# A change to a kernel

A Trainium2 kernel in Tile for eight cores. Each change is traced through the code before it is run; then its result is given, and at the end why.

## The inputs

From the reference program:

~~~python
D_MODEL = 2048
BATCH = 1
SEQ = 256
DEPTH = 1
GDN_HEADS = 8
GDN_DK = D_MODEL // 16
GDN_DV = D_MODEL // GDN_HEADS
GDN_QK = GDN_HEADS * GDN_DK
GDN_V = GDN_HEADS * GDN_DV
CONV_WIDTH = 4
RET_HEADS = 8
RET_DK = D_MODEL // 16
RET_DV = D_MODEL // RET_HEADS
RET_QK = RET_HEADS * RET_DK
RET_V = RET_HEADS * RET_DV
ROPE_BASE = 10000.0
CHUNK = 64
D_FF = ((8 * D_MODEL // 3 + 255) // 256) * 256
EPS = 1e-6
IN_SPLITS = (2 * GDN_QK + GDN_V, GDN_V, GDN_HEADS, GDN_HEADS,
             RET_QK, RET_QK, RET_V, RET_V, D_MODEL, D_MODEL)
N_IN = sum(IN_SPLITS)
kernel_name = "hybrid_gdn_retention_gated_merge"
_drawn_inputs = setup_float32
def setup_float32(seed: int = 0) -> dict:
    key = jax.random.key(0)
    ks = jax.random.split(key, 16)
    f32 = jnp.float32
    x = jax.random.normal(ks[0], (BATCH, SEQ, D_MODEL), f32)
    norm1_w = 1.0 + 0.02 * jax.random.normal(ks[1], (DEPTH, D_MODEL), f32)
    w_in = jax.random.normal(ks[2], (DEPTH, D_MODEL, N_IN), f32) * D_MODEL ** -0.5
    conv_w = jax.random.normal(ks[3], (DEPTH, CONV_WIDTH, 2 * GDN_QK + GDN_V), f32) * CONV_WIDTH ** -0.5
    a_log = jnp.log(jax.random.uniform(ks[4], (DEPTH, GDN_HEADS), f32, 1.0, 16.0))
    dt = jnp.exp(jax.random.uniform(ks[5], (DEPTH, GDN_HEADS), f32, float(np.log(1e-3)), float(np.log(1e-1))))
    dt_bias = dt + jnp.log(-jnp.expm1(-dt))
    gdn_norm_w = 1.0 + 0.02 * jax.random.normal(ks[6], (DEPTH, GDN_DV), f32)
    ret_norm_w = 1.0 + 0.02 * jax.random.normal(ks[7], (DEPTH, RET_V), f32)
    w_out = jax.random.normal(ks[8], (DEPTH, D_MODEL, D_MODEL), f32) * D_MODEL ** -0.5
    norm2_w = 1.0 + 0.02 * jax.random.normal(ks[9], (DEPTH, D_MODEL), f32)
    w_gate = jax.random.normal(ks[10], (DEPTH, D_MODEL, D_FF), f32) * D_MODEL ** -0.5
    w_up = jax.random.normal(ks[11], (DEPTH, D_MODEL, D_FF), f32) * D_MODEL ** -0.5
    w_down = jax.random.normal(ks[12], (DEPTH, D_FF, D_MODEL), f32) * D_FF ** -0.5
    norm_f_w = 1.0 + 0.02 * jax.random.normal(ks[13], (D_MODEL,), f32)
    return {"x": x, "norm1_w": norm1_w, "w_in": w_in, "conv_w": conv_w, "a_log": a_log,
            "dt_bias": dt_bias, "gdn_norm_w": gdn_norm_w, "ret_norm_w": ret_norm_w,
            "w_out": w_out, "norm2_w": norm2_w, "w_gate": w_gate, "w_up": w_up,
            "w_down": w_down, "norm_f_w": norm_f_w}
def setup_float32(seed=0):
    import zlib
    import numpy as np
    out = dict(_drawn_inputs(seed))
    spreads = {}
    factors = {'norm1_w': 3.097,
     'gdn_norm_w': 26.863,
     'ret_norm_w': 26.787,
     'norm2_w': 12.971,
     'norm_f_w': 7.703}
    for name, (base, spread) in spreads.items():
        noise = np.random.default_rng([zlib.crc32(name.encode()), seed]).standard_normal(out[name].shape)
        drawn = base * np.exp(spread * noise) if base else spread * noise
        out[name] = __import__('jax').numpy.asarray(drawn.astype(out[name].dtype))
    for name, factor in factors.items():
        out[name] = (out[name] * factor).astype(out[name].dtype)
    return out
def setup_inputs():
    return {k: jnp.asarray(v).astype(jnp.bfloat16) for k, v in setup_float32(0).items()}
~~~

## The kernel

This version passes the check below. Parts that the changes do not touch are left out, as marked.

~~~python
import heapq
from collections import deque
import numpy as np
import ml_dtypes
import concourse.bass as bass
import concourse.tile as tile
from concourse import mybir
BF = mybir.dt.bfloat16
F32 = mybir.dt.float32
A = mybir.AluOpType
AF = mybir.ActivationFunctionType
PE = mybir.EngineType.PE
# ... lines 13 to 15 left out
D = 2048
# ... lines 17 to 28 left out
def _const_tables():
    i = np.arange(128)[:, None]
    j = np.arange(128)[None, :]
    ident = (i == j).astype(np.float32)
    perm = np.zeros((128, 128), np.float32)
# ... lines 34 to 36 left out
    lev = np.zeros((128, 128), np.float32)
# ... lines 38 to 41 left out
    small = np.concatenate([lev, lev.T, perm], 1)
    inv = 10000.0 ** (-np.arange(0, 128, 2, dtype=np.float64) / 128)
    ang = np.arange(256, dtype=np.float64)[:, None] * inv[None, :]
    cos = np.concatenate([np.cos(ang), np.cos(ang)], 1).T
    sin = np.concatenate([np.sin(ang), np.sin(ang)], 1).T
    pos = np.arange(256, dtype=np.float64)[None, :]
    heads = []
    for h in range(8):
# ... lines 50 to 56 stand in the diff
class Pacer:
    def __init__(self):
        self.t = 0.0
        self.jobs = deque()
        self.due = []
        self.n = 0
    def at(self, delay, fn):
        self.n += 1
        heapq.heappush(self.due, (self.t + delay, self.n, fn))
# ... lines 66 to 68 left out
    def add(self, *jobs):
        self.jobs.extend(jobs)
    def step(self):
# ... lines 72 to 80 left out
    def fill(self, ns):
        end = self.t + ns
        while self.t < end and self.step():
            pass
    def until(self, cond):
        while not cond():
            if not self.step():
                if cond() or not self.due:
                    break
                t, _, fn = heapq.heappop(self.due)
                self.t = max(self.t, t)
                fn()
def kernel(tc: tile.TileContext, ins: dict, outs: list) -> None:
# ... lines 94 to 98 left out
    x = ins["x"]
    w_in = ins["w_in"]
    out = outs[0]
    V, S_, P_, T = nc.vector, nc.scalar, nc.gpsimd, nc.tensor
    pace = Pacer()
    with (
        tc.sbuf_pool(name="keep", bufs=1) as kp,
        tc.sbuf_pool(name="wpool", bufs=1) as wp,
        tc.sbuf_pool(name="work", bufs=1) as wk,
        tc.sbuf_pool(name="rot", bufs=2) as rt,
        tc.psum_pool(name="pd", bufs=3) as pd,
        tc.psum_pool(name="pg", bufs=1) as pg,
        tc.psum_pool(name="pm", bufs=3) as pm,
        tc.manual_schedule(engines={PE}),
    ):
# ... lines 114 to 116 left out
        with tc.collective(
            replica_groups=[list(range(8))], shared_outs=[s[:] for s in shared], sems=4
        ) as cc:
            def gather(idx, dst, src, cc=cc, ns=3000):
                inc = cc.remote_dma_broadcast_einops(
# ... lines 122 to 132 stand in the diff
                    nc.sync.dma_start(
                        xt[t][:, hf * 1024 : (hf + 1) * 1024],
                        x[0, t * 128 : (t + 1) * 128, hf * 1024 : (hf + 1) * 1024],
                    )
            stream = []
            def bulk(dst, src, flight=4):
                d = nc.sync.dma_start(dst, src)
                if len(stream) >= flight:
                    tc.add_manual_dep(
                        d.ins,
                        stream[-flight].ins.name,
                        mybir.DependencyInfo(
                            mybir.DependencyClass.Sync, mybir.DependencyReason.DATA
                        ),
                        reason="bulk in flight",
# ... lines 148 to 155 stand in the diff
            P_.dma_start(alog_b[:, 0:1], ins["a_log"][0:1, bass.ds(pid, 1)].to_broadcast([128, 1]))
            rows2 = wk.tile([4, 512], BF, name="rows2")
            for d0, c0, m in ((0, 1024, 128), (128, 0, 128), (256, 2048, 256)):
# ... lines 159 to 173 stand in the diff
            load_in(wc, 256, 2048, 256)
# ... lines 175 to 181 stand in the diff
            load_in(wt, 512, 12304, 256)
            load_in(wt, 768, 10256, 256)
            load_in(wt, 1024, 14352, 256)
            wo = wk.tile([128, 16, 256], BF, name="wo")
            for k0 in (0, 8):
                bulk(
                    wo[:, k0 : k0 + 8, :],
                    ins["w_out"][0, k0 * 128 : (k0 + 8) * 128, :].rearrange("(k p) c -> p k c", p=128),
                )
# ... lines 191 to 197 stand in the diff
            P_.memset(neghalf, -0.5)
            P_.memset(cst[:, 2:3], 1.0)
            ones = wk.tile([128, 1], BF, name="ones")
            P_.memset(ones[:], 1.0)
            identf = wk.tile([128, 128], F32, name="identf")
            P_.tensor_copy(identf[:], ident)
            S_.preload_act_table_set("natural_log_exp_and_others")
            rk_i = [None]
            def rsqrt(out_, in_, n):
                rk_i[0] = P_.tensor_tensor(out_, in_, cst[:, 0:n], A.pow)
            rows_ps = pm.tile([128, 16], BF, name="pmt")
            T.transpose(rows_ps[:], rows1[0:16, :], ident[0:16, 0:16])
            cols1 = wk.tile([128, 16], F32, name="cols1")
            V.tensor_copy(cols1[:], rows_ps[:])
            uT = wp.tile([128, 16, 256], BF, name="uT", offset=118784)
            st = wk.tile([128, 12], F32, name="st")
            ms, rs1, hr1 = st[:, 4:6], st[:, 6:8], st[:, 8:10]
            for hf in range(2):
                for t in range(2):
                    half = xt[t][:, hf * 1024 : (hf + 1) * 1024]
                    tp = pm.tile([128, 8, 128], BF, name="pmt")
                    for kk in range(8):
                        T.transpose(tp[:, kk, :], half[:, kk * 128 : (kk + 1) * 128], ident)
                    sq = wp.tile(
                        [128, 1024], BF, name=f"sq{hf}{t}", offset=65536 + 2048 * (2 * hf + t)
                    )
                    acc = st[:, 2 * hf + t : 2 * hf + t + 1]
                    if hf + t == 0:
                        V.scalar_tensor_tensor(sq[:], half, 1.0, half, A.mult, A.mult, accum_out=acc)
                    else:
                        S_.activation(sq[:], half, AF.Square, accum_out=acc)
                    if hf + t == 2:
                        V.tensor_tensor(ms, st[:, 0:2], st[:, 2:4], A.add)
                        V.tensor_scalar(ms, ms, 1.0 / D, EPS, A.mult, A.add)
# ... lines 232 to 240 left out
                    for kk in range(nv, 8):
                        k = hf * 8 + kk
                        S_.activation(
                            uT[:, k, t * 128 : (t + 1) * 128],
                            tp[:, kk, :],
                            AF.Copy,
                            scale=cols1[:, k : k + 1],
                        )
            def job_c(c0s, evacs):
                pss = [pd.tile([128, 256], F32, name="dps") for _ in c0s]
                for h8 in range(2):
                    for c0, ps in zip(c0s, pss):
                        for k in range(h8 * 8, h8 * 8 + 8):
                            T.matmul(
                                ps[:], wc[:, k, c0 : c0 + 128], uT[:, k, :], start=(k == 0), stop=(k == 15)
                            )
                            yield 131
                for ps, ev in zip(pss, evacs):
                    ev(ps)
            def job_t(t, c0, ev):
                ps = pd.tile([128, 256], F32, name="dps")
                for k in range(16):
                    T.matmul(
                        ps[:],
                        uT[:, k, t * 128 : (t + 1) * 128],
                        wt[:, k, c0 : c0 + 256],
# ... lines 267 to 270 left out
                ev(ps)
# ... lines 272 to 277 left out
            def conv_silu(ps, r0, dst, after, eng=V):
                pp = rt.tile([128, 256], F32, name="pp")
                V.tensor_tensor(pp[:], ps[:], rrow[:], A.mult)
                acc = rt.tile([128, 256], F32, name="cacc")
                eng.tensor_scalar(acc[:], pp[:], cols[:, r0 + 3 : r0 + 4], None, A.mult)
                for j in range(1, 4):
                    eng.scalar_tensor_tensor(
                        acc[:, j:256],
                        pp[:, 0 : 256 - j],
                        cols[:, r0 + 3 - j : r0 + 4 - j],
                        acc[:, j:256],
                        A.mult,
                        A.add,
                    )
                with tc.issue_after(last[after].ins):
                    return S_.activation(dst, acc[:], AF.Silu)
            def ev_k(ps):
# ... lines 295 to 304 left out
                for i in range(4):
                    T.transpose(
                        cv_ps[:, 4 * i : 4 * i + 4], rows2[:, i * 128 : (i + 1) * 128], ident[0:4, 0:4]
# ... lines 308 to 310 left out
                last["silu_k"] = conv_silu(ps, 0, ksT[:], "ln")
            def ev_q(ps):
                conv_silu(ps, 4, qsT[:], "exp")
            def ev_v(j):
                return lambda ps: conv_silu(ps, 8 + 4 * j, vsT[:, j, :], "exp")
            pace.add(job_c([0], [ev_k]))
            pace.fill(8 * 131)
            ab_ps = pm.tile([128, 2, 16], F32, name="pmt")
            for t in range(2):
                for k in range(16):
                    T.matmul(
                        ab_ps[:, t, :],
                        uT[:, k, t * 128 : (t + 1) * 128],
                        wab[:, k, :],
# ... lines 325 to 340 left out
            V.tensor_scalar(xa, ab[:, :, 1], alog[:, 1:2], None, A.add)
            V.scalar_tensor_tensor(sp, xa, -1.0, xa, A.mult, A.min)
            S_.activation(sp, sp, AF.Exp)
            S_.activation(ea, alog[:, 0:1], AF.Exp)
            S_.activation(beta, ab[:, :, 0], AF.Exp, scale=-1.0)
            V.tensor_scalar(sp, sp, 1.0, None, A.add)
            ln_i = S_.activation(sp, sp, AF.Ln)
            last["ln"] = ln_i
            with tc.issue_after(ln_i.ins):
                S_.preload_act_table_set("silu_and_others")
            V.scalar_tensor_tensor(sp, xa, 0.0, sp, A.max, A.add)
            V.tensor_scalar(g, sp, ea, -1.0, A.mult, A.mult)
            V.tensor_scalar(beta, beta, 1.0, None, A.add)
            V.reciprocal(beta, beta)
            rot = [wk.tile([128, 256], BF, name=f"rot{s}") for s in range(2)]
            sc = wk.tile([128, 384], BF, name="sc")
            ready = set()
            def ev_r(s):
                def f(ps):
                    raw = rt.tile([128, 256], BF, name="rraw", bufs=1)
                    V.tensor_tensor(raw[:], ps[:], rrow[:], A.mult)
                    t1 = rt.tile([128, 256], BF, name="rt1", bufs=1)
                    P_.tensor_tensor(t1[:], raw[:], rotab[:, 512 * s : 512 * s + 256], A.mult)
                    def g_():
                        pr = pm.tile([128, 256], F32, name="pmt")
                        T.matmul(pr[:], perm, raw[:], start=True, stop=True)
                        t2 = rt.tile([128, 256], BF, name="rt2", bufs=1)
                        V.tensor_tensor(t2[:], pr[:], rotab[:, 512 * s + 256 : 512 * s + 512], A.mult)
                        V.tensor_tensor(rot[s][:], t1[:], t2[:], A.add)
                        ready.add(s)
                        if len(ready) == 2:
                            pace.at(1300, scores)
                    pace.at(800, g_)
                return f
            def scores():
# ... lines 376 to 382 left out
                ready.add("sc")
                for fn in waiting:
                    pace.at(1800, fn)
            waiting = []
            rv = [wk.tile([128, 256], BF, name=f"rv{t}") for t in range(2)]
            pb = [wk.tile([128, 256], BF, name=f"pb{t}") for t in range(2)]
            def ev_rv(t):
                def f(ps):
                    S_.activation(rv[t][:], ps[:], AF.Copy, scale=st[:, 6 + t : 7 + t])
                    if "sc" in ready:
                        pace.at(1500, lambda: ob(t))
                    else:
                        waiting.append(lambda: ob(t))
                return f
            def ob(t):
# ... lines 398 to 403 left out
                bst = rt.tile([128, 6], F32, name="bst")
                V.bn_stats(bst[:], ob_ps[:])
                mv = rt.tile([128, 4], F32, name="mv")
                V.bn_aggr(mv[:, 0:2], bst[:])
                V.tensor_scalar(mv[:, 2:3], mv[:, 1:2], EPS, None, A.add)
                rsqrt(mv[:, 3:4], mv[:, 2:3], 1)
                obn = rt.tile([128, 256], BF, name="obn")
                V.tensor_scalar(obn[:], ob_ps[:], mv[:, 0:1], mv[:, 3:4], A.subtract, A.mult)
                V.scalar_tensor_tensor(pb[t][:], obn[:], 0.5, rw[:], A.mult, A.mult)
            gt = [[wk.tile([128, 256], BF, name=f"gt{i}{t}") for i in range(4)] for t in range(2)]
            pa = [wk.tile([128, 256], BF, name=f"pa{t}") for t in range(2)]
            def ev_g(t, i):
                def f(ps):
                    if i % 2 == 0:
                        S_.activation(gt[t][i][:], ps[:], AF.Silu, scale=st[:, 6 + t : 7 + t])
                    else:
                        S_.activation(gt[t][i][:], ps[:], AF.Tanh, scale=st[:, 8 + t : 9 + t])
                    if i == 1:
                        m1 = rt.tile([128, 256], BF, name="m1")
                        V.scalar_tensor_tensor(m1[:], gt[t][1][:], 1.0, gt[t][0][:], A.add, A.mult)
                        V.tensor_tensor(gt[t][0][:], m1[:], pa[t][:], A.mult)
                    if i == 3:
                        mb = rt.tile([128, 256], BF, name="mb")
                        V.scalar_tensor_tensor(mb[:], gt[t][3][:], 1.0, gt[t][2][:], A.add, A.mult)
                        V.tensor_tensor(mb[:], mb[:], pb[t][:], A.mult)
                        mx = rt.tile([128, 256], BF, name="mx")
                        V.tensor_tensor(mx[:], gt[t][0][:], mb[:], A.add)
                        def send():
                            mx_ps = pm.tile([128, 256], BF, name="pmt")
                            for j in range(2):
                                T.transpose(
                                    mx_ps[:, j * 128 : (j + 1) * 128], mx[:, j * 128 : (j + 1) * 128], ident
                                )
                            mxT = wk.tile([128, 256], BF, name=f"mxT{t}")
                            V.tensor_copy(mxT[:], mx_ps[:])
                            gather(t, mixall[t], mxT[:])
                            pace.at(4300, lambda: out_proj(t))
                        pace.at(2000, send)
                return f
            h1 = [wk.tile([128, 2, 128], BF, name=f"h1_{t}") for t in range(2)]
            rs2 = [wk.tile([128, 128], F32, name=f"rs2_{t}") for t in range(2)]
            cols2 = wk.tile([128, 2], F32, name="cols2")
            xoT = wk.tile([128, 2, 256], BF, name="xoT")
            def out_proj(t):
                ps = pd.tile([128, 2, 128], F32, name="dps")
                for j in range(2):
                    for k in range(16):
                        T.matmul(
                            ps[:, j, :],
# ... lines 453 to 457 left out
                pace.t += 2100
                V.tensor_tensor(h1[t][:], ps[:], xoT[:, :, t * 128 : (t + 1) * 128], A.add)
                sq = rt.tile([128, 2, 128], BF, name="hsq")
                S_.activation(sq[:], h1[t][:], AF.Square)
                hpay = wk.tile([128, 257], BF, name=f"hpay{t}")
                for j in range(2):
                    V.tensor_scalar(
                        hpay[:, j * 128 : (j + 1) * 128], h1[t][:, j, :], cols2[:, j : j + 1], None, A.mult
                    )
                def send():
# ... lines 468 to 471 left out
                    gather(2 + t, hall[t], hpay[:])
                    ready.add(("hall", t))
                pace.at(900, send)
            def rstd2(t):
                r2 = rt.tile([128, 4], F32, name="r2")
                V.reduce_sum(r2[:, 0:1], hall[t][:, :, 256:257], axis=mybir.AxisListType.XY)
                V.tensor_scalar(r2[:, 1:2], r2[:, 0:1], 1.0 / D, EPS, A.mult, A.add)
# ... lines 479 to 484 left out
            pace.until(lambda: not pace.jobs)
            pace.add(
# ... lines 487 to 504 left out
            P_.tensor_scalar(muif[:], levT, -1.0, None, A.is_ge)
            P_.tensor_scalar(mui, levT, -1.0, None, A.is_ge)
            P_.tensor_scalar(msl, lev, 0.0, None, A.is_ge)
            mk = {l: wk.tile([128, 256], BF, name=f"mk{l}") for l in (2, 3, 4)}
            for l in mk:
                P_.tensor_scalar(mk[l][:], small[:, 0:256], float(l), None, A.is_equal)
            pace.fill(1500)
# ... lines 512 to 523 left out
            dd = wp.tile([128, 2, 256], F32, name="dd", offset=110592)
# ... lines 525 to 529 left out
            lexp = wp.tile([128, 2, 256], BF, name="lexp", offset=110592 + 2048)
# ... lines 531 to 550 left out
            P_.tensor_tensor(
# ... lines 552 to 557 left out
            def sumsq(src, o, eng):
                sqk = rt.tile([128, 256], BF, name="sqk")
                eng.tensor_tensor(sqk[:], src[:], src[:], A.mult)
# ... lines 561 to 570 left out
            pace.fill(1500)
            kk_ps = pm.tile([128, 2, 128], F32, name="pmt")
            for t in range(2):
                ts = slice(t * 128, (t + 1) * 128)
                T.matmul(kk_ps[:, t, :], ksT[:, ts], ksT[:, ts], start=True, stop=True)
            mm_kss = sumsq(ksT, 0, V)
            pace.fill(500)
# ... lines 578 to 581 left out
            V.tensor_scalar(kss, ss_ps[:, 0:2], EPS, None, A.add)
            V.reciprocal(rk2, kss)
# ... lines 584 to 593 left out
            wfb = wk.tile([128, 256], BF, name="wfb")
            xo = wk.tile([128, 2, 256], BF, name="xo")
            rows3 = wk.tile([2, 128], BF, name="rows3")
            with tc.issue_after(last["rk"].ins):
                P_.dma_start(gw[:], ins["gdn_norm_w"][0:1, :].to_broadcast([128, 256]))
                P_.dma_start(rw[:], ins["ret_norm_w"][0:1, :].to_broadcast([128, 256]))
                P_.dma_start(
                    wfb[:], ins["norm_f_w"][:].rearrange("(o c) -> o c", o=1).to_broadcast([128, 256])
                )
                P_.dma_start(
                    xo[:], x[0, :, bass.ds(pid * 256, 256)].rearrange("(t p) c -> p t c", p=128)
                )
                P_.dma_start(rows3[:], ins["norm2_w"][0, :].rearrange("(k c) -> k c", c=128))
            V.tensor_tensor(br, beta, rk, A.mult)
            V.tensor_tensor(cB, nbr[:, 1:2], eg[:, 1:2], A.mult)
            pace.fill(2400)
            ant_ps = pm.tile([128, 2, 128], BF, name="pmt")
            for t in range(2):
                T.transpose(ant_ps[:, t, :], an[:, t, :], ident)
# ... lines 613 to 615 left out
            def level(l, eng, tr):
                c = wp.tile(
# ... lines 618 to 620 left out
                    offset=(116224 if tr else 113664) + 512 * l,
                )
                src, lv = (ant, levT) if tr else (an, lev)
                if eng is P_:
                    P_.tensor_tensor(
                        c[:],
                        mk[l][:, 128 * tr : 128 * tr + 128].unsqueeze(1).to_broadcast([128, 2, 128]),
                        src[:],
                        A.mult,
                    )
                else:
                    V.scalar_tensor_tensor(
                        c[:], lv.unsqueeze(1).to_broadcast([128, 2, 128]), float(l), src[:], A.is_equal, A.mult
                    )
                (clt if tr else cl)[l] = c
# ... lines 636 to 654 stand in the diff
            P2 = wk.tile([128, 2, 128], BF, name="P2")
            P2T = wk.tile([128, 2, 128], BF, name="P2T")
            V.tensor_copy(P2[:], gx[:, 0:2, :])
            S_.copy(P2T[:], gy[:, 0:2, :])
            X = rt.tile([128, 2, 128], BF, name="X")
# ... lines 660 to 677 stand in the diff
                if l < 4:
# ... lines 679 to 690 stand in the diff
            bv = [wk.tile([128, 256], BF, name=f"bv{t}") for t in range(2)]
            def v_side(t):
                v_ps = pm.tile([128, 256], BF, name="pmt")
                for j in range(2):
                    T.transpose(
                        v_ps[:, j * 128 : (j + 1) * 128], vsT[:, j, t * 128 : (t + 1) * 128], ident
# ... lines 697 to 701 left out
                T.transpose(kt_ps[:], ksT[:, 0:128], ident)
                V.tensor_scalar(kSc[:], kt_ps[:], ek, None, A.mult)
            def q_side():
                qk_ps = pm.tile([128, 2, 128], F32, name="pmt")
                for t in range(2):
                    ts = slice(t * 128, (t + 1) * 128)
                    T.matmul(qk_ps[:, t, :], ksT[:, ts], qsT[:, ts], start=True, stop=True)
                V.tensor_tensor(attT[:], qk_ps[:], lm[:, 1, :, :], A.mult)
                P_.tensor_tensor(qgB[:], qsT[:, 128:256], egrow[:], A.mult)
                sumsq(qsT, 2, P_)()
# ... lines 712 to 718 stand in the diff
                V.tensor_copy(ZY[:], gy[:, 0:2, :])
                if not lastl:
# ... lines 721 to 741 stand in the diff
            V.tensor_copy(uA[:], u_ps[:])
            q_side()
            pace.fill(500)
            s_ps = pm.tile([128, 256], F32, name="pmt")
            T.matmul(s_ps[:], kSc[:], uA[:], start=True, stop=True)
            St = wk.tile([128, 256], BF, name="S")
# ... lines 748 to 754 stand in the diff
                    junk[:], oa[:], 1.0, oa[:], A.mult, A.mult, accum_out=ra[:, t : t + 1]
                )
                V.tensor_scalar(
# ... lines 758 to 783 stand in the diff
                ("w_up", 0, 384, 768),
                ("w_gate", 384, 704, 384),
                ("w_up", 384, 640, 768 + 384),
                ("w_up", 640, 704, 704),
            ):
                step = 4 if hi - lo > 64 else 16
                for k0 in range(0, 16, step):
                    bulk(
                        wgu[:, k0 : k0 + step, dst0 : dst0 + hi - lo],
# ... lines 793 to 804 stand in the diff
                    for j in range(2):
                        T.transpose(
                            xo_ps[:, j, t * 128 : (t + 1) * 128], xo[:, t, j * 128 : (j + 1) * 128], ident
                        )
                V.tensor_copy(xoT[:], xo_ps[:])
                c2_ps = pm.tile([128, 2], BF, name="pmt")
                T.transpose(c2_ps[:], rows3[:], ident[0:2, 0:2])
                V.tensor_copy(cols2[:], c2_ps[:])
            pace.at(2500, own_cols)
# ... lines 814 to 822 stand in the diff
                for s in range(n):
                    for k in range(16):
                        c0 = s * 768 + m * 128
                        T.matmul(
                            ps[:, s, :],
                            wgu[:, k, c0 : c0 + 128],
# ... lines 829 to 833 left out
                def ev():
                    rsb = rs2[t][:].unsqueeze(1).to_broadcast([128, n, 128])
                    gu = rt.tile([128, n, 128], BF, name=f"gu{n}")
                    V.tensor_tensor(gu[:], ps[:], rsb, A.mult)
                    sg = rt.tile([128, 128], BF, name="sg")
                    if n == 2:
# ... lines 840 to 847 stand in the diff
                if m == 0:
                    pace.at(900, ev0)
                else:
                    ev()
                ready.add(("gu", t, m))
            rs_mm = {}
            if ("hall", 0) not in ready:
                pace.until(lambda: ("hall", 0) in ready)
            rs_mm[0] = rstd2(0)
            order = (0, 1, 2, 5, 3, 4)
            pace.add(*[job_gu(0, m) for m in order])
# ... lines 859 to 867 stand in the diff
            pace.add(*[job_gu(1, m) for m in order])
            pace.until(lambda: not pace.jobs)
            gather(1, aall[1], apay[1][:].rearrange("p m t -> p (m t)"), cc2, 6000)
            epsc = wk.tile([128, 1], F32, name="epsc")
# ... lines 872 to 933 stand in the diff
~~~

## The check

Each version is built for the chip and then run in the instruction-level simulator with its race detector on. The run must end, and the outputs must be finite and agree with the reference within bounds. A version can fail by a data race, a semaphore race, a deadlock, NaN or inf, wrong values, a read of memory that it has not written, or a refusal by the build. The simulator fills memory that was never written with NaN and refuses most reads of bytes that still belong to an earlier tile. Tile gives a tile its slot at its first write; tiles of one tag take their slots in the order in which the code first writes them, while other ready work may be reordered; a deadlock over slots is found when the kernel is built. The race detector takes semaphore waits and drains, with what follows from them, as order. Queue order serves between TensorE's matmuls and transposes, except in the row-tile case below; on another engine it does not order a compute instruction's write after an earlier compute instruction's read, whatever the distance. It also counts as data races, when nothing orders them, two engines on one PSUM bank and 32-partition quadrant, reads included; two matmuls from different row tiles of one tiling mode into one bank and quadrant; and two Pool instructions in which different Q7 cores both read or both write the same 16 partitions, the cores being counted from each operand's start partition. A wait on an engine's compute instruction covers its earlier compute instructions. Most reads of SBUF or PSUM bytes last written under another tensor's name are refused, padding included.

## Change 1, to the kernel above

~~~diff
--- before.py
+++ after.py
@@ -50,7 +50,8 @@
         lg = np.log1p(-(2.0 ** (-5.0 - h)))
         gq = np.exp(pos * lg)
         gk = np.exp(-pos * lg) * 128.0**-0.5
-        heads.append(np.concatenate([cos * gq, sin * gq, cos * gk, sin * gk], 1))
+        own_half = (np.arange(128)[:, None] // 64 == h % 2).astype(np.float64)
+        heads.append(np.concatenate([cos * gq, sin * gq, cos * gk, sin * gk, own_half], 1))
     heads = np.stack(heads)
     b = lambda a: np.ascontiguousarray(a.astype(ml_dtypes.bfloat16))
     return b(ident), b(small), b(heads)
@@ -122,11 +123,11 @@
                     dst[:], src, remote_sem=cc.sems[idx], repeat="R p f -> S p R f"
                 )
                 cc.wait_inc(cc.sems[idx], inc, acquire=[dst[:]], expected_ns=ns)
+            rows1 = wk.tile([16, 128], BF, name="rows1")
+            S_.dma_start(rows1[0:16, :], ins["norm1_w"][0, :].rearrange("(k c) -> k c", c=128))
             ident_t = wk.tile([128, 128], BF, name="ident")
             S_.dma_start(ident_t[:], ident_d[:, :])
             ident = ident_t[:]
-            rows1 = wk.tile([16, 128], BF, name="rows1")
-            S_.dma_start(rows1[0:16, :], ins["norm1_w"][0, :].rearrange("(k c) -> k c", c=128))
             xt = [wp.tile([128, D], BF, name=f"x{t}", offset=110592 + 4096 * t) for t in range(2)]
             for hf in range(2):
                 for t in range(2):
@@ -148,8 +149,6 @@
                     )
                 stream.append(d)
                 return d
-            wab = wk.tile([128, 16, 16], BF, name="wab")
-            bulk(wab[:], w_in[0, :, 6144:6160].rearrange("(k p) c -> p k c", p=128))
             pid = nc.partition_id()
             alog_b = wk.tile([128, 2], BF, name="alog_b")
             P_.dma_start(alog_b[:, 1:2], ins["dt_bias"][0:1, bass.ds(pid, 1)].to_broadcast([128, 1]))
@@ -159,15 +158,18 @@
                 P_.dma_start(rows2[:, d0 : d0 + m], ins["conv_w"][0, :, bass.ds(pid * m + c0, m)])
             wc = wp.tile([128, 16, 768], BF, name="wc", offset=0)
             wt = wp.tile([128, 16, 1280], BF, name="wt", offset=24576)
-            def load_in(dst, c0, off, n, step=8):
-                for k0 in range(0, 16, step):
+            def load_in(dst, c0, off, n, ks=(0, 8), step=8):
+                for k0 in ks:
                     bulk(
                         dst[:, k0 : k0 + step, c0 : c0 + n],
                         w_in[0, k0 * 128 : (k0 + step) * 128, bass.ds(off + pid * n, n)].rearrange(
                             "(k p) c -> p k c", p=128
                         ),
                     )
-            load_in(wc, 0, 1024, 128)
+            load_in(wc, 0, 1024, 128, (0,))
+            wab = wk.tile([128, 16, 16], BF, name="wab")
+            bulk(wab[:], w_in[0, :, 6144:6160].rearrange("(k p) c -> p k c", p=128))
+            load_in(wc, 0, 1024, 128, (8,))
             small = wk.tile([128, 384], BF, name="small")
             bulk(small[:], small_d[:, :])
             lev, levT, perm = (small[:, 128 * i : 128 * i + 128] for i in range(3))
@@ -175,7 +177,7 @@
             load_in(wt, 0, 8208, 256)
             load_in(wc, 128, 0, 128)
             load_in(wc, 512, 6160, 128)
-            rotab = wk.tile([128, 1024], BF, name="rotab")
+            rotab = wk.tile([128, 1025], BF, name="rotab")
             bulk(rotab[:], heads_d[bass.ds(pid, 1), :, :].rearrange("o p c -> p (o c)"))
             load_in(wt, 256, 4096, 256)
             load_in(wc, 640, 7184, 128)
@@ -191,7 +193,7 @@
             warm = wp.tile([128, 512], BF, name="warm", offset=118784)
             V.memset(warm[:], 0.0)
             warm_ps = pd.tile([128, 512], F32, name="dps")
-            for _ in range(7):
+            for _ in range(5):
                 T.matmul(warm_ps[:], warm[:, 0:128], warm[:], start=True, stop=True)
             cst = wk.tile([128, 4], F32, name="cst")
             neghalf = cst[:, 0:2]
@@ -636,19 +638,17 @@
             level(0, V, False)
             level(0, V, True)
             identb = ident.unsqueeze(1).to_broadcast([128, 2, 128])
-            def mm2(ps, o, lhs, rhs, acc=None):
+            def mm2(ps, o, lhs, rhs):
                 for t in range(2):
-                    T.matmul(ps[:, o + t, :], lhs[:, t, :], rhs[:, t, :], start=True, stop=acc is None)
-                    if acc is not None:
-                        T.matmul(ps[:, o + t, :], ident, acc[:, t, :], start=False, stop=True)
-                pace.t += 150
+                    T.matmul(ps[:, o + t, :], lhs[:, t, :], rhs[:, t, :], start=True, stop=True)
+                pace.t += 130
             def pair():
                 return (
                     pg.tile([128, 4, 128], F32, name="gX"),
                     pg.tile([128, 4, 128], F32, name="gY"),
                 )
             P, PT = cl[0], clt[0]
-            pace.fill(1200)
+            pace.fill(1600)
             gx, gy = pair()
             mm2(gx, 0, PT, P)
             mm2(gy, 0, P, PT)
@@ -660,18 +660,21 @@
             Y = rt.tile([128, 2, 128], BF, name="Y")
             V.tensor_tensor(X[:], P[:], identb, A.add)
             V.tensor_tensor(Y[:], PT[:], identb, A.add)
-            pace.fill(1400)
+            pace.fill(1800)
             gx, gy = pair()
             mm2(gx, 0, P2T, P2)
             mm2(gy, 0, P2, P2T)
-            mm2(gx, 2, P2T, X, X)
-            mm2(gy, 2, P2, Y, Y)
-            P4X = wk.tile([128, 4, 128], BF, name="P4X")
-            P4Y = wk.tile([128, 4, 128], BF, name="P4Y")
-            V.tensor_copy(P4X[:], gx[:])
-            S_.copy(P4Y[:], gy[:])
-            P4, P4T = P4X[:, 0:2, :], P4Y[:, 0:2, :]
-            X, Y = P4X[:, 2:4, :], P4Y[:, 2:4, :]
+            mm2(gx, 2, P2T, X)
+            mm2(gy, 2, P2, Y)
+            P4 = wk.tile([128, 2, 128], BF, name="P4")
+            P4T = wk.tile([128, 2, 128], BF, name="P4T")
+            X2 = rt.tile([128, 2, 128], BF, name="X")
+            Y2 = rt.tile([128, 2, 128], BF, name="Y")
+            V.tensor_copy(P4[:], gx[:, 0:2, :])
+            S_.copy(P4T[:], gy[:, 0:2, :])
+            V.tensor_tensor(Y2[:], gy[:, 2:4, :], Y[:], A.add)
+            V.tensor_tensor(X2[:], gx[:, 2:4, :], X[:], A.add)
+            X, Y = X2, Y2
             for l in range(1, 5):
                 e = V if l < 2 else P_
                 level(l, e, False)
@@ -679,12 +682,13 @@
                     level(l, e, True)
             pace.fill(1000)
             gx, gy = pair()
-            mm2(gx, 0, P4T, X, X)
-            mm2(gy, 0, P4, Y, Y)
-            X = rt.tile([128, 2, 128], BF, name="X")
-            Y = rt.tile([128, 2, 128], BF, name="Y")
-            V.tensor_copy(X[:], gx[:, 0:2, :])
-            S_.copy(Y[:], gy[:, 0:2, :])
+            mm2(gx, 0, P4T, X)
+            mm2(gy, 0, P4, Y)
+            X2 = rt.tile([128, 2, 128], BF, name="X")
+            Y2 = rt.tile([128, 2, 128], BF, name="Y")
+            V.tensor_tensor(Y2[:], gy[:, 0:2, :], Y[:], A.add)
+            V.tensor_tensor(X2[:], gx[:, 0:2, :], X[:], A.add)
+            X, Y = X2, Y2
             attT = wk.tile([128, 2, 128], BF, name="attT")
             qgB = wk.tile([128, 128], BF, name="qgB")
             kSc = wk.tile([128, 128], BF, name="kSc")
@@ -712,7 +716,7 @@
                 V.tensor_scalar(qe[:], ss_ps[:, 2:4], EPS, 128.0 * EPS, A.add, A.mult)
             for l in range(1, 5):
                 lastl = l == 4
-                pace.fill(650)
+                pace.fill(800)
                 gx, gy = pair()
                 ZY = rt.tile([128, 2, 128], BF, name="ZY")
                 mm2(gy, 0, cl[l], Y)
@@ -721,21 +725,21 @@
                     ZX = rt.tile([128, 2, 128], BF, name="ZX")
                     mm2(gx, 0, clt[l], X)
                     S_.copy(ZX[:], gx[:, 0:2, :])
-                pace.fill(650)
+                pace.fill(800)
                 gx, gy = pair()
-                mm2(gy, 0, X, ZY, Y)
+                mm2(gy, 0, X, ZY)
                 Y2 = rt.tile([128, 2, 128], BF, name="Y")
-                V.tensor_copy(Y2[:], gy[:, 0:2, :])
+                V.tensor_tensor(Y2[:], gy[:, 0:2, :], Y[:], A.add)
                 if not lastl:
-                    mm2(gx, 0, Y, ZX, X)
+                    mm2(gx, 0, Y, ZX)
                     X2 = rt.tile([128, 2, 128], BF, name="X")
-                    S_.copy(X2[:], gx[:, 0:2, :])
+                    V.tensor_tensor(X2[:], gx[:, 0:2, :], X[:], A.add)
                     X = X2
                 Y = Y2
                 if l == 1:
                     pace.at(300, lambda: v_side(0))
                     pace.at(900, lambda: v_side(1))
-            pace.fill(650)
+            pace.fill(800)
             u_ps = pm.tile([128, 256], F32, name="pmt")
             T.matmul(u_ps[:], Y[:, 0, :], bv[0][:], start=True, stop=True)
             uA = wk.tile([128, 256], BF, name="uA")
@@ -748,7 +752,7 @@
             V.tensor_copy(St[:], s_ps[:])
             ra = wk.tile([128, 4], F32, name="ra")
             def oa_post(t, o_ps):
-                oa = rt.tile([128, 256], F32, name="oa", bufs=1)
+                oa = rt.tile([128, 256], F32, name="oa")
                 S_.copy(oa[:], o_ps[:])
                 junk = rt.tile([128, 256], BF, name="junk", bufs=1)
                 V.scalar_tensor_tensor(
@@ -758,26 +762,30 @@
                     ra[:, t : t + 1], ra[:, t : t + 1], 1.0 / 256, qe[:, t : t + 1], A.mult, A.add
                 )
                 rsqrt(ra[:, 2 + t : 3 + t], ra[:, t : t + 1], 1)
+                return oa
+            def oa_norm(t, oa):
                 V.tensor_scalar(oa[:], oa[:], ra[:, 2 + t : 3 + t], 0.5, A.mult, A.mult)
                 V.tensor_tensor(pa[t][:], oa[:], gw[:], A.mult)
             o_ps = pm.tile([128, 256], F32, name="pmt")
             T.matmul(o_ps[:], attT[:, 0, :], uA[:], start=True, stop=True)
-            oa_post(0, o_ps)
-            pace.fill(650)
+            oa0 = oa_post(0, o_ps)
+            pace.fill(800)
             ks_ps = pm.tile([128, 256], F32, name="pmt")
             T.matmul(ks_ps[:], ksT[:, 128:256], St[:], start=True, stop=True)
             rB = wk.tile([128, 256], BF, name="rB")
             V.scalar_tensor_tensor(rB[:], ks_ps[:], cB, bv[1][:], A.mult, A.add)
-            pace.fill(650)
+            pace.fill(800)
             ub_ps = pm.tile([128, 256], F32, name="pmt")
             T.matmul(ub_ps[:], Y[:, 1, :], rB[:], start=True, stop=True)
             uB = wk.tile([128, 256], BF, name="uB")
-            V.tensor_copy(uB[:], ub_ps[:])
-            pace.fill(650)
+            uB_i = V.tensor_copy(uB[:], ub_ps[:])
+            with tc.issue_after(uB_i.ins):
+                oa_norm(0, oa0)
+            pace.fill(800)
             o_ps = pm.tile([128, 256], F32, name="pmt")
             T.matmul(o_ps[:], qgB[:], St[:], start=True, stop=False)
             T.matmul(o_ps[:], attT[:, 1, :], uB[:], start=False, stop=True)
-            oa_post(1, o_ps)
+            oa_norm(1, oa_post(1, o_ps))
             wgu = wp.tile([128, 16, 2 * FF], BF, name="wgu", offset=65536)
             for nm, lo, hi, dst0 in (
                 ("w_gate", 0, 384, 0),
@@ -793,12 +801,15 @@
                         ins[nm][0, k0 * 128 : (k0 + step) * 128, lo:hi].rearrange("(k p) c -> p k c", p=128),
                         3,
                     )
-            wd = wp.tile([128, 8, 6, 256], BF, name="wd", offset=0)
+            wd = wp.tile([128, 8, 5, 256], BF, name="wd", offset=0)
+            wdp = wp.tile([128, 4, 256], BF, name="wdp", offset=20480)
             def load_wd():
                 wdv = ins["w_down"][0].rearrange("(r f) c -> r f c", r=8)
                 for r in range(8):
-                    bulk(wd[:, r, 0:5, :], wdv[r, 0:640, :].rearrange("(m p) c -> p m c", p=128), 3)
-                bulk(wd[64:128, :, 5, :], wdv[:, 640:704, :].rearrange("r p c -> p r c"), 3)
+                    bulk(wd[:, r, :, :], wdv[r, 0:640, :].rearrange("(m p) c -> p m c", p=128), 3)
+                wdo = wdv[:, 640:704, :].rearrange("(j two) f c -> two f j c", two=2)
+                for o in range(2):
+                    bulk(wdp[64 * o : 64 * o + 64, :, :], wdo[o], 3)
             def own_cols():
                 xo_ps = pm.tile([128, 2, 256], BF, name="pmt")
                 for t in range(2):
@@ -814,9 +825,9 @@
             pace.until(lambda: not pace.jobs)
             load_wd()
             apay = [wp.tile([128, 6, 128], BF, name=f"apay{t}", offset=118784 + 1536 * t) for t in range(2)]
-            fpt = [wp.tile([128, 257], BF, name=f"fp{t}", offset=121856 + 544 * t) for t in range(2)]
-            for t in range(2):
-                P_.memset(apay[t][0:64, 5, :], 0.0)
+            fpt = [wp.tile([128, 2, 129], BF, name=f"fp{t}", offset=121856 + 544 * t) for t in range(2)]
+            half = wk.tile([128, 1], F32, name="half")
+            V.tensor_copy(half[:], rotab[:, 1024:1025])
             def job_gu(t, m):
                 n = 2 if m < 5 else 1
                 ps = pd.tile([128, n, 128], F32, name="dps")
@@ -840,8 +851,19 @@
                         last["sg"] = S_.activation(sg[:], gu[:, 0, :], AF.Silu)
                         V.tensor_tensor(apay[t][:, m, :], sg[:], gu[:, 1, :], A.mult)
                     else:
-                        S_.activation(sg[64:128, :], gu[0:64, 0, :], AF.Silu)
-                        V.tensor_tensor(apay[t][64:128, 5, :], sg[64:128, :], gu[64:128, 0, :], A.mult)
+                        u2 = rt.tile([128, 128], BF, name="u2", bufs=1)
+                        V.tensor_copy(u2[0:64, :], gu[64:128, 0, :])
+                        for o, up in ((64, gu[64:128, 0, :]), (0, u2[0:64, :])):
+                            S_.activation(sg[o : o + 64, :], gu[0:64, 0, :], AF.Silu)
+                            V.scalar_tensor_tensor(
+                                apay[t][o : o + 64, 5, :],
+                                sg[o : o + 64, :],
+                                half[o : o + 64, :],
+                                up,
+                                A.mult,
+                                A.mult,
+                            )
+                    ready.add(("gu", t, m))
                 def ev0():
                     rs_mm[t]()
                     ev()
@@ -859,9 +881,9 @@
             pace.until(lambda: ("hall", 1) in ready)
             rs_mm[1] = rstd2(1)
         aall = [wp.tile([128, 8, 768], BF, name=f"aall{t}", offset=24576 + 12288 * t) for t in range(2)]
-        fall = [wp.tile([128, 8, 257], BF, name=f"fall{t}", offset=49152 + 4160 * t) for t in range(2)]
+        fall = [wp.tile([128, 2, 8, 129], BF, name=f"fall{t}", offset=49152 + 4160 * t) for t in range(2)]
         with tc.collective(
-            replica_groups=[list(range(8))], shared_outs=[s[:] for s in aall + fall], sems=4
+            replica_groups=[list(range(8))], shared_outs=[s[:] for s in aall + fall], sems=6
         ) as cc2:
             pace.until(lambda: not pace.jobs)
             gather(0, aall[0], apay[0][:].rearrange("p m t -> p (m t)"), cc2, 6000)
@@ -872,62 +894,50 @@
             V.memset(epsc[:], EPS)
             with tc.issue_after(last["sg"].ins):
                 S_.preload_act_table(AF.Sqrt)
-            fss = [wk.tile([128, 4], F32, name=f"fs{t}") for t in range(2)]
+            fss = [wk.tile([128, 5], F32, name=f"fs{t}") for t in range(2)]
+            def gather_y(t, j):
+                inc = cc2.remote_dma_broadcast_einops(
+                    fall[t][:, j, :, :], fpt[t][:, j, :], remote_sem=cc2.sems[2 + 2 * t + j], repeat="R p f -> S p R f"
+                )
+                cc2.wait_inc(cc2.sems[2 + 2 * t + j], inc, acquire=[fall[t][:, j, :, :]], expected_ns=3000)
             def down(t):
-                y = pd.tile([128, 256], F32, name="dps")
-                first = True
-                for r in range(8):
-                    for m in range(5):
-                        T.matmul(
-                            y[:],
-                            aall[t][:, r, m * 128 : (m + 1) * 128],
-                            wd[:, r, m, :],
-                            start=first,
-                            stop=False,
-                            skip_group_check=True,
-                        )
-                        first = False
-                for r in range(8):
-                    T.matmul(
-                        y[:],
-                        aall[t][64:128, r, 640:768],
-                        wd[64:128, r, 5, :],
-                        start=False,
-                        stop=False,
-                        skip_group_check=True,
-                    )
+                am = wp.tile([128, 4, 128], BF, name=f"am{t}", offset=123008 + 1024 * t)
+                ao = aall[t][:, :, 640:768].rearrange("p (j two) f -> p j two f", two=2)
+                V.tensor_tensor(am[:], ao[:, :, 0, :], ao[:, :, 1, :], A.add)
                 for j in range(2):
-                    T.matmul(
-                        y[:, j * 128 : (j + 1) * 128],
-                        h1[t][:, j, :],
-                        ident,
-                        start=False,
-                        stop=(j == 1),
-                        skip_group_check=True,
-                    )
-                return y
-            def send_y(t, y):
-                fp, fs = fpt[t], fss[t]
-                js = rt.tile([128, 256], BF, name="junk", bufs=1)
-                S_.activation(js[:], y[:], AF.Square, accum_out=fs[:, 0:1])
-                V.tensor_tensor(fp[:, 0:256], y[:], wfb[:], A.mult)
-                V.tensor_copy(fp[:, 256:257], fs[:, 0:1])
-                gather(2 + t, fall[t], fp[:], cc2)
+                    cs = slice(j * 128, (j + 1) * 128)
+                    y = pd.tile([128, 128], F32, name="dps")
+                    for i in range(44):
+                        r, m = divmod(i, 5)
+                        lhs = aall[t][:, r, m * 128 : (m + 1) * 128] if i < 40 else am[:, i - 40, :]
+                        rhs = wd[:, r, m, cs] if i < 40 else wdp[:, i - 40, cs]
+                        T.matmul(y[:], lhs, rhs, start=(i == 0), stop=False)
+                    T.matmul(y[:], h1[t][:, j, :], ident, start=False, stop=True)
+                    js = rt.tile([128, 128], BF, name="junk", bufs=1)
+                    V.tensor_tensor(fpt[t][:, j, 0:128], y[:], wfb[:, cs], A.mult)
+                    S_.activation(js[:], y[:], AF.Square, accum_out=fss[t][:, j : j + 1])
+                    V.tensor_copy(fpt[t][:, j, 128:129], fss[t][:, j : j + 1])
+                    gather_y(t, j)
             def final(t):
                 fs = fss[t]
-                V.reduce_sum(fs[:, 1:2], fall[t][:, :, 256:257], axis=mybir.AxisListType.XY)
-                S_.activation(fs[:, 2:3], fs[:, 1:2], AF.Sqrt, scale=1.0 / D, bias=epsc[:])
-                V.reciprocal(fs[:, 3:4], fs[:, 2:3])
+                V.reduce_sum(fs[:, 2:3], fall[t][:, :, :, 128:129], axis=mybir.AxisListType.XYZ)
+                S_.activation(fs[:, 3:4], fs[:, 2:3], AF.Sqrt, scale=1.0 / D, bias=epsc[:])
+                V.reciprocal(fs[:, 4:5], fs[:, 3:4])
                 fin = wp.tile([128, 8, 256], BF, name=f"fin{t}", offset=110592 + 4096 * t)
                 ov = out[0, t * 128 : (t + 1) * 128, :].rearrange("p (r c) -> p r c", r=8)
-                S_.activation(fin[:, 5:8, :], fall[t][:, 5:8, 0:256], AF.Copy, scale=fs[:, 3:4])
-                S_.dma_start(ov[:, 5:8, :], fin[:, 5:8, :])
-                for lo, hi in ((0, 3), (3, 5)):
-                    V.tensor_scalar(fin[:, lo:hi, :], fall[t][:, lo:hi, 0:256], fs[:, 3:4], None, A.mult)
-                    nc.sync.dma_start(ov[:, lo:hi, :], fin[:, lo:hi, :])
-            with tc.manual_schedule(engines={mybir.EngineType.DVE, mybir.EngineType.Activation, mybir.EngineType.Pool}):
-                send_y(0, down(0))
-                y1 = down(1)
+                fv = fin[:].rearrange("p r (j c) -> p r j c", j=2)
+                fa = fall[t][:].rearrange("p j r c -> p r j c")
+                for eng, lo, hi in ((V, 0, 1), (S_, 5, 6), (V, 1, 3), (S_, 6, 8), (V, 3, 5)):
+                    src = fa[:, lo:hi, :, 0:128]
+                    if eng is V:
+                        V.tensor_scalar(fv[:, lo:hi], src, fs[:, 4:5], None, A.mult)
+                    else:
+                        S_.activation(fv[:, lo:hi], src, AF.Copy, scale=fs[:, 4:5])
+                    (S_ if lo == 6 else nc.sync).dma_start(ov[:, lo:hi, :], fin[:, lo:hi, :])
+            with tc.manual_schedule(
+                engines={mybir.EngineType.DVE, mybir.EngineType.Activation, mybir.EngineType.Pool}
+            ):
+                down(0)
+                down(1)
                 final(0)
-                send_y(1, y1)
                 final(1)
~~~

### Trace

1. The hunks in order.
- `heads` gains a column `own_half`: 1025 columns.
- `rows1` and its DMA move ahead of `ident_t`.
- `wab` moves between two halves of `load_in(wc, 0, 1024, 128, ...)`; `load_in` gains `ks`.
- `rotab` becomes [128, 1025].
- Warm matmuls go from 7 to 5.
- `mm2` loses `acc`; V adds from PSUM replace identity matmuls; `P4X`/`P4Y` become `P4`, `P4T` and tags `X`, `Y`; fills grow.
- `oa` takes two slots; `oa_norm` is split off and issued after `uB_i`.
- `wd` shrinks; `wdp` is new at 20480.
- `fpt` is [128,2,129]; `half` replaces the `apay` memsets; block m=5 is written in both halves.
- `fall` is [128,2,8,129], `sems=6`; `gather_y` is new, and `down` and `final` are rewritten.

2. Loads. `ks=(0,)` issues k 0..7, `ks=(8,)` issues 8..15, and other calls default to `(0, 8)`, so every byte of `wc` is still loaded. `wab` is filled before the `ab_ps` matmuls name it. `rows1` is only reordered. The declaration of `heads_d` is left out; the table has 5 parts, 4×256+1 = 1025, matching `rotab`. The old slices end at 1024, so none shifts.

3. Solver algebra. Before, `mm2(gx, 2, P2T, X, X)` gave P2T.T·X + X in PSUM. Now the product stays in fp32 PSUM and `V.tensor_tensor(X2[:], gx[:, 2:4, :], X[:], A.add)` adds X. The value is the same, with one PSUM input and one SBUF input, which VectorE permits. Each matmul is now a complete group with `start=True, stop=True`. Do bits of a neighbour group matter? The four outputs of `gx` are separate columns in one bank and nothing accumulates, so clearing bits loses no data.

4. Slots of tags `X` and `Y` (two each). Y0 comes from PT; Y1 reads Y0; the third tile takes Y0's slot and its add reads Y1. At l=1, `mm2(gy, 0, cl[l], Y)` reads the third, then Y2 takes Y1's slot, whose readers were emitted earlier. `mm2(gx, 0, Y, ZX)` uses old Y because `Y = Y2` comes afterwards. At l=4 no X2 is made. No tile waits on a later reader.

5. Banks. ACT copies `gy[:, 0:2, :]` while V adds from `gy[:, 2:4, :]`: is that a collision? The pair is on one tile and one bank, and Tile orders any two engines within a bank. The next `pair()` waits for these readers through the single slot of each tag. Closed.

6. `oa`. oa0 and oa1 have separate slots, so oa0 can live through `oa_post(1)`'s start. The edge goes from `uB_i` to V work traced after it, and `uB` needs only `rB` and `Y`; no cycle. A sharper question: `ev_g` with i=1 reads `pa[t]`, and `pa[0]` is now traced two fills later, with larger fills pulling jobs forward. If the job of `ev_g(0, 1)` ended inside those fills, its read would precede the write in trace order. The job list (lines 487 to 504) is left out. Printed fills up to `oa_norm(0)` sum to about 19.6 us if each is counted, against 31 us for fifteen blocks of 16 matmuls, about 2.1 us each, so the list does not run dry, but the place of that job is not visible. It stays an open risk.

7. Regions. `wd` is 8·5·256·2 = 20480 bytes, `wdp` 2048 more, ending at 22528, below 24576. `fpt` is 516 bytes in steps of 544, ending at 122916; `am` starts at 123008 and ends at 125056, inside the range that `uT` used (to 126976). `fall` is 4128 in steps of 4160. All clear.

8. Half blocks. For o=64, inputs are `sg[64:128]`, `half[64:128]`, `gu[64:128]`; for o=0, `sg[0:64]`, `half[0:64]`, `u2[0:64]`. Each instruction's SBUF inputs start in one quadrant, so the hang that the Trainium skill describes on its VectorE page has no A. `u2` is written before use. Both halves of `apay[t][:, 5, :]` are written, so dropping the memset leaves no hole. The rebinding of `half` comes after the earlier loop ran its instructions at once.

9. Ownership. Even h owns rows 0..63, odd h rows 64..127; other rows are finite values times 0. In `down`, `ao[:, :, 0, :] + ao[:, :, 1, :]` joins ranks 2j and 2j+1. `wdo[0]` holds ranks 2j for partitions 0..63, and `wdo[1]` ranks 2j+1 for 64..127. Products match for j = 0, 1 and 3 alike.

10. `down` loop. i=0: r=0,m=0, start; i=39: r=7,m=4; i=40..43 use `am` and `wdp`; the h1 matmul stops. Four `dps` tiles share three slots; the fourth waits for the first's V and ACT readers, which precede it. V and ACT both read `y`; same-bank ordering covers them. `fpt[..., 128:129]` follows the ACT accumulator through a tracked dependency.

11. Semaphores. `aall` uses 0 and 1; `2 + 2 * t + j` gives 2, 3, 4, 5: six, one transfer each. Each destination `fall[t][:, j, :, :]` is a disjoint contiguous block [128,8,129], and each wait acquires its own block. Every core sends both halves for t=0 in the same order before `final(0)`, so no ring of waits forms.

12. `final`. Sums read all 16 columns at index 128. Views [128,n,2,128] agree between `fv` and `fa`; ranges 0-1, 1-3, 3-5, 5-6, 6-8 cover eight ranks. The row pitch of 258 bytes is element aligned. `fs` columns 2, 3 and 4 follow the two partial sums.

13. Forecast. No printed line yields a certain fault. The riskiest new access that closes is the joined m=5 block, closed by the two-half write in the `for o, up` loop and the matching `wdo[o]` loads. The open exposure is the late `pa[0]` against unseen job order. A pass is the likelier result.

Verdict before the run: it passes the check (chance of passing: 72 in 100).

### Result

The version read memory that it had not written, or went out of bounds.

~~~text
concourse.bass_interp.WorkerFailure: Worker process crashed during simulation: 1 (exit code 1), 2 (exit code 1), 3 (exit code 1), 4 (exit code 1), 5 (exit code 1), 6 (exit code 1), 7 (exit code 1), 8 (exit code 1)
Worker 1 raised RuntimeError: Attempt to read data for sbuf tensor pa0_340 (id: 56) accessed memory that's uninitialized
(The other workers' errors are in this exception's `raised`, and on stderr.)
~~~

## Trying a fix

Step 6 named this risk. The message's `pa0_340` is likely `pa[0]`, read by `ev_g(0, 1)`, a job likely finished in grown fills before `oa_norm(0, oa0)` is traced. The product must follow that write; holding it also covers `pa[1]` and the `i == 3` sum, wherever fills end.

~~~diff
--- before.py
+++ after.py
@@ -415,4 +415,6 @@
             gt = [[wk.tile([128, 256], BF, name=f"gt{i}{t}") for i in range(4)] for t in range(2)]
             pa = [wk.tile([128, 256], BF, name=f"pa{t}") for t in range(2)]
+            pa_done = set()
+            held = ([], [])
             def ev_g(t, i):
                 def f(ps):
@@ -421,4 +423,9 @@
                     else:
                         S_.activation(gt[t][i][:], ps[:], AF.Tanh, scale=st[:, 8 + t : 9 + t])
+                    if t in pa_done:
+                        merge()
+                    else:
+                        held[t].append(merge)
+                def merge():
                     if i == 1:
                         m1 = rt.tile([128, 256], BF, name="m1")
@@ -767,4 +774,7 @@
                 V.tensor_scalar(oa[:], oa[:], ra[:, 2 + t : 3 + t], 0.5, A.mult, A.mult)
                 V.tensor_tensor(pa[t][:], oa[:], gw[:], A.mult)
+                pa_done.add(t)
+                for fn in held[t]:
+                    fn()
             o_ps = pm.tile([128, 256], F32, name="pmt")
             T.matmul(o_ps[:], attT[:, 0, :], uA[:], start=True, stop=True)
~~~

Every read of `pa[t]` is now traced after its write, and held merges keep job order, so `i == 1` precedes `i == 3`. The activations still free the `dps` slots at once. No tile is added. Held VectorE work may carry the edge to `uB_i`, which does not depend on it. The remaining risk is a fault that this one hid, in unseen job timing or in the rewritten `down` and `final`. Chance of passing: 77 in 100.

The patched version passed the check.

The run confirms that tracing the `pa[t]` product after its write cures the read; no chip ran it. It adds no wait for `pb[t]`, whose read in `i == 3` still rests on pacing and is another place to mend. In the held `i == 3` work the first two VectorE instructions need nothing of `pa[t]`, yet they too are traced after its write; the sum into `mx` needs it through `gt[t][0]`. That `i == 1` comes before `i == 3` is a guess at the left-out job list.

## Why change 1 failed

Tile orders a read after a write only if the write was traced first (from the code and Tile's access history). Before the change only pacing protected the read: printed fills of 15850 ns stood between the filling of the job list and the write of `pa[0]`, now 19600 ns, and the read tested no key that the write sets.

On a chip, not run, the product would take stale SBUF bytes, so the output would be wrong.

The trace in hindsight. Step 6 reached the place and left it: "It stays an open risk", and step 13 still forecast a pass. Its 19.6 us is right, but it was compared with the 31 us of all fifteen blocks. Whether the list runs dry does not matter; what matters is when the job of `ev_g(0, 1)` ends. Nor was the old sum, 15850 ns, formed.

Printed code gave an estimate, though the list is left out. At the 16 × 131 = 2096 ns of a one-block `job_c`, the old position allows about seven whole jobs, the new one nine. Two rotations, q, two v and two rv make seven blocks, and the `wt` loads bring offset 8208 (rv) first, then 4096 and 12304, the i=0 and i=1 gates. With the gates of t=0 next, block 9 is likely that of `ev_g(0, 1)`.

Step 6 also says the edge goes to "V work traced after it"; `tc.issue_after(uB_i.ins)` covers only the instructions inside its block: `oa_norm(0, oa0)` and, in the patched version, the merges that it releases. It moves nothing in trace order.

To carry over. When a change lengthens fills of a paced job queue or moves a tile's first write past more fills, divide the pacing time before that write by the job length and see whether a callback that reads the tile can now be traced first.
